# A change to a kernel

A Trainium2 kernel in raw Bass. Each change is traced through the code before it is run; then its result is given, and at the end why.

## The inputs

From the reference program:

~~~python
D_MODEL = 1024
BATCH = 1
SEQ = 1024
DEPTH = 1
DEC_BATCH = 8
DEC_SEQ = 1
PAST_LEN = 2048
PAGE_SIZE = 128
HEAD_DIM = 64
N_HEADS_SB = 8
SB_WIDTH = N_HEADS_SB * HEAD_DIM
SB_BLOCK = 128
SB_BIAS_INIT = -6.0
DIL_CONFIGS = ((128, 1), (512, 4), (2048, 16))
N_DIL_GROUPS = len(DIL_CONFIGS)
HEADS_PER_GROUP = 4
DIL_GROUP_WIDTH = HEADS_PER_GROUP * HEAD_DIM
DIL_WIDTH = N_DIL_GROUPS * DIL_GROUP_WIDTH
IN_SPLITS = (SB_WIDTH,) * 3 + (DIL_WIDTH,) * 3 + (D_MODEL,) * 2
IN_WIDTH = sum(IN_SPLITS)
ROPE_THETA = 10000.0
RMS_EPS = 1e-6
N_EXPERTS = 64
N_EXPERT_GROUPS = 8
TOPK_GROUPS = 4
TOP_K = 8
D_EXPERT = 256
D_SHARED = 256
ROUTED_SCALE = 2.5
MOE_BLOCK_PROMPT = 128
MOE_BLOCK_SAMPLE = 8
kernel_name = 'hybrid_stickbreak_dilated_moe_step'
F32 = jnp.float32
_drawn_inputs = setup_inputs
def setup_inputs(seed: int = 0) -> dict:
    key = jax.random.key(seed)
    ks = iter(jax.random.split(key, 32))
    def nrm(shape, scale=1.0):
        return jax.random.normal(next(ks), shape, jnp.float32) * scale
    def gain(shape):
        return 1.0 + nrm(shape, 0.02)
    n_pages = PAST_LEN // PAGE_SIZE
    n_used = DEC_BATCH * n_pages
    n_pool = n_used + max(1, n_used // 4)
    inp = {}
    inp['x_prompt'] = nrm((BATCH, SEQ, D_MODEL))
    inp['x_sample'] = nrm((DEC_BATCH, DEC_SEQ, D_MODEL))
    inp['cache_sb_kv'] = nrm((DEPTH, n_pool, PAGE_SIZE, 2, N_HEADS_SB, HEAD_DIM))
    inp['page_table'] = jax.random.permutation(next(ks), n_pool)[:n_used].reshape(DEC_BATCH, n_pages).astype(jnp.int32)
    for g, (win, _) in enumerate(DIL_CONFIGS):
        inp['cache_win%d_kv' % g] = nrm((DEPTH, DEC_BATCH, min(win, PAST_LEN), 2, HEADS_PER_GROUP, HEAD_DIM))
    inp['norm1_g'] = gain((DEPTH, D_MODEL))
    inp['w_in'] = nrm((DEPTH, D_MODEL, IN_WIDTH), D_MODEL ** -0.5)
    inp['qn_g'] = gain((DEPTH, HEAD_DIM))
    inp['kn_g'] = gain((DEPTH, HEAD_DIM))
    inp['sb_bias'] = SB_BIAS_INIT + nrm((DEPTH, N_HEADS_SB), 0.1)
    inp['w_br_a'] = nrm((DEPTH, SB_WIDTH, D_MODEL), SB_WIDTH ** -0.5)
    inp['w_br_b'] = nrm((DEPTH, DIL_GROUP_WIDTH, D_MODEL), DIL_GROUP_WIDTH ** -0.5)
    inp['w_out'] = nrm((DEPTH, D_MODEL, D_MODEL), D_MODEL ** -0.5)
    inp['norm2_g'] = gain((DEPTH, D_MODEL))
    inp['w_router'] = nrm((DEPTH, D_MODEL, N_EXPERTS), D_MODEL ** -0.5)
    inp['router_bias'] = nrm((DEPTH, N_EXPERTS), 0.01)
    inp['w_e_gate'] = nrm((DEPTH, N_EXPERTS, D_MODEL, D_EXPERT), D_MODEL ** -0.5)
    inp['w_e_up'] = nrm((DEPTH, N_EXPERTS, D_MODEL, D_EXPERT), D_MODEL ** -0.5)
    inp['w_e_down'] = nrm((DEPTH, N_EXPERTS, D_EXPERT, D_MODEL), D_EXPERT ** -0.5)
    inp['w_s_gate'] = nrm((DEPTH, D_MODEL, D_SHARED), D_MODEL ** -0.5)
    inp['w_s_up'] = nrm((DEPTH, D_MODEL, D_SHARED), D_MODEL ** -0.5)
    inp['w_s_down'] = nrm((DEPTH, D_SHARED, D_MODEL), D_SHARED ** -0.5)
    return inp
def setup_inputs(seed=0):
    import zlib
    import numpy as np
    out = dict(_drawn_inputs(seed))
    spreads = {}
    factors = {'qn_g': 3.554, 'kn_g': 3.178}
    for name, (base, spread) in spreads.items():
        noise = np.random.default_rng([zlib.crc32(name.encode()), seed]).standard_normal(out[name].shape)
        drawn = base * np.exp(spread * noise) if base else spread * noise
        out[name] = __import__('jax').numpy.asarray(drawn.astype(out[name].dtype))
    for name, factor in factors.items():
        out[name] = (out[name] * factor).astype(out[name].dtype)
    return out
~~~

## The kernel

This version passes the check below. Parts that the changes do not touch are left out, as marked.

~~~python
import math
from contextlib import ExitStack
import numpy as np
import concourse.bass as bass
from concourse import mybir
ALU = mybir.AluOpType
ACT = mybir.ActivationFunctionType
F32 = mybir.dt.float32
F32R = mybir.dt.float32r
I32 = mybir.dt.int32
AX_X = mybir.AxisListType.X
P = 128
D = 1024
S = 1024
NS = 8
T = S + NS
NT = S // P + 1
# ... lines 18 to 20 left out
HD = 64
SBH = 8
SBW = SBH * HD
WIN = (128, 512, 2048)
DIL = (1, 4, 16)
NG = 3
GH = 4
GW = GH * HD
DW = NG * GW
KC = D // P
E = 64
# ... lines 32 to 35 left out
DE = 256
BLK = 160
QT = 4
TURN = 2
NBLK = -(-((T * TOPK + E * (BLK - 1)) // BLK) // TURN) * TURN
# ... lines 41 to 45 left out
ORDER = (0, 1, 2, 6, 7, 3, 4, 5)
def plan_projection():
    items = []
# ... lines 49 to 55 left out
def build(nc, a, o):
    (y_prompt, y_sample, sb_prompt, sb_sample, win0_p, win0_s, win1_p, win1_s, win2_p, win2_s) = o
    win_p, win_s = (win0_p, win1_p, win2_p), (win0_s, win1_s, win2_s)
    caches = (a["cache_win0_kv"], a["cache_win1_kv"], a["cache_win2_kv"])
# ... lines 60 to 75 left out
    with ExitStack() as ctx:
        sb = lambda name, shape, dt=F32: ctx.enter_context(nc.sbuf_tensor(name, shape, dt))
# ... lines 78 to 84 left out
        expert_row = sb("expert_row", [1, NBLK + 1], I32)
# ... lines 86 to 102 left out
def phase_project(nc, a, o, sc, ident, turned):
    (y_prompt, y_sample, sb_prompt, sb_sample, win0_p, win0_s, win1_p, win1_s, win2_p, win2_s) = o
    win_p, win_s = (win0_p, win1_p, win2_p), (win0_s, win1_s, win2_s)
    items = plan_projection()
    NI = len(items)
    NSTAGE = 4
    w_view = a["w_in"][0].rearrange("(p c) n -> p c n", c=KC)
    NK = len(ORDER)
    RING = 9
    GP = 4
# ... lines 113 to 120 stand in the diff
        sb = lambda name, shape, dt=F32: ctx.enter_context(nc.sbuf_tensor(name, shape, dt))
        sem = sc["semaphore"]
# ... lines 123 to 157 left out
        w_in = [sem(f"w_in{i}") for i in range(KC)]
        w_hi_ready = sem("w_hi_ready")
        w_lo_pool = sem("w_lo_pool")
        w_lo_dve = sem("w_lo_dve")
# ... lines 162 to 178 left out
        normed = sem("normed")
# ... lines 180 to 187 left out
        n_normed = [sum(x["normed"] for x in items[:i]) for i in range(NI + 1)]
        n_turned = [sum(x["turned"] for x in items[:i]) for i in range(NI + 1)]
        def width_of(u):
            return 512 if ORDER[u // KC] < 7 else 256
# ... lines 192 to 203 stand in the diff
            return wring[:, u % RING, 0, :width_of(u)]
        def w_lo(u):
            return wring[:, u % RING, 1, :width_of(u)]
        def stores(i):
# ... lines 208 to 215 left out
            if n >= 3:
                for half in range(items[i]["w"] // GW):
                    part, g = divmod(2 * (n - 3) + half, NG)
# ... lines 219 to 231 left out
        with nc.Block() as block:
# ... lines 233 to 290 left out
            def _(pool):
                pool.memset(eps[:, :], EPS).then_inc(eps_set, 1)
                def low_w(u):
                    pool.wait_ge(w_hi_ready, u + 1)
                    pool.tensor_tensor(w_lo(u), w_raw(u), w_hi(u).bitcast(F32), ALU.subtract).then_inc(w_lo_pool, 1)
                for u in range(KC):
# ... lines 297 to 304 stand in the diff
                    m = rows_of(t)
# ... lines 306 to 309 left out
                    pool.tensor_tensor(sqr[:m, :], s_, s_, ALU.mult).then_inc(sqr_ready, 1)
# ... lines 311 to 394 left out
            def _(dve):
# ... lines 396 to 438 left out
                def low_w(u):
                    dve.wait_ge(w_hi_ready, u + 1)
                    dve.tensor_tensor(w_lo(u), w_raw(u), w_hi(u).bitcast(F32), ALU.subtract).then_inc(w_lo_dve, 1)
                def score_keys(n):
# ... lines 443 to 451 left out
                    dve.tensor_reduce(s_z[:, s, c * GP:(c + 1) * GP, :].rearrange("p a h -> p (a h)"),
                                      prod.rearrange("p a (h d) -> p (a h) d", d=HD), AX_X, ALU.add).then_inc(s_score_ready, 1)
# ... lines 454 to 458 left out
                chain(dve.tensor_scalar(qkgain[:, 0, :], qkgain[:, 0, :], HD ** -0.5, None, ALU.mult))
                scale_x(2)
                for i in range(NI):
                    k, t = divmod(i, NT)
                    if i + 1 < NT:
# ... lines 464 to 476 stand in the diff
                    m = rows_of(t)
# ... lines 478 to 521 left out
def phase_stick(nc, a, o, sc, ident, turned, oT):
    QC = 512
    R = 2
    RZ = 3
    items = []
    for hp in range(SBH // 2):
        for c in range(S // QC):
            top = (c + 1) * QC // P - 1
            for kb in range(top, -1, -1):
                off = max(0, kb * P - c * QC)
# ... lines 532 to 537 stand in the diff
    NVB = 4
    L = 5
# ... lines 540 to 542 left out
    HH = SBH // 2
    HW = HH * HD
# ... lines 545 to 550 left out
    with ExitStack() as ctx:
        sb = lambda name, shape, dt=F32: ctx.enter_context(nc.sbuf_tensor(name, shape, dt))
        sem = sc["semaphore"]
        v = sb("v_rows", [P, S // P, SBW])
        bias = sb("bias", [P, SBH])
        ntri = sb("ntri", [P, P])
        nones = sb("nones", [P, P])
        before = sb("before", [P, P])
# ... lines 559 to 567 stand in the diff
        s_soft = sb("s_soft", [P, 2, NPAGES + 2, SBH])
        s_span = sb("s_span", [P, 2, NPAGES + NPAGES // 2, SBH])
# ... lines 570 to 575 left out
        pZ = ctx.enter_context(nc.psum_tensor("pZ", [P, RZ, 2, QC], F32))
        pO = ctx.enter_context(nc.psum_tensor("pO", [P, QC], F32))
        pS = ctx.enter_context(nc.psum_tensor("pS", [P, 512], F32))
# ... lines 579 to 582 left out
        v_in = sem("p_v_in")
# ... lines 584 to 586 left out
        ln_ready = sem("p_ln_ready")
# ... lines 588 to 593 stand in the diff
        pv_done = sem("p_pv_done")
# ... lines 595 to 597 left out
        vs_in = [sem(f"s_v_in{i}") for i in range(NVB)]
# ... lines 599 to 614 left out
        with nc.Block() as block:
# ... lines 616 to 632 left out
            def _(dve):
# ... lines 634 to 639 left out
                for i in range(-1, TICKS):
                    j = i - 1
                    if 0 <= j < NI:
                        off, h = items[j]["off"], 2 * items[j]["hp"]
                        dve.wait_ge(ln_ready, j + 1)
                        if j >= R:
                            dve.wait_ge(sums_ready, j - R + 1)
                            dve.wait_ge(later_ready, j - R + 1)
                        for par in range(2):
# ... lines 649 to 654 stand in the diff
                        dve.wait_ge(pv_done, j + 1)
                        dve.tensor_copy(oT[:, it["hp"], it["c"] * QC:(it["c"] + 1) * QC], pO[:, :]).then_inc(out_copied, 1)
                    j = i + 1
                    if j < NI:
                        off, h = items[j]["off"], 2 * items[j]["hp"]
# ... lines 660 to 700 left out
            def _(pool):
# ... lines 702 to 709 left out
                for i in range(TICKS):
                    if i < NI:
                        it = items[i]
                        off, prev = it["off"], it["prev"]
                        pool.wait_ge(soft_ready, i + 1)
                        if it["diag"]:
                            d = soft[:, i % R, :, off:off + P]
                            pool.tensor_tensor(d, d, before[:, :].unsqueeze(1).broadcast_to([P, 2, P]), ALU.mult).then_inc(soft_masked, 1)
# ... lines 718 to 725 stand in the diff
                        if prev < QC:
                            pool.wait_ge(later_ready, i)
                            last = pool.tensor_tensor(dst[:, :, prev:], old[:, :, prev:], s_[:, :, prev:], ALU.add)
                        last.then_inc(later_ready, 1)
                    j = i - 1
                    if 0 <= j < NI and items[j]["diag"]:
                        pool.wait_ge(prob_ready, j + 1)
                        d = prob[:, j % R, :, items[j]["off"]:items[j]["off"] + P]
                        pool.tensor_tensor(d, d, before[:, :].unsqueeze(1).broadcast_to([P, 2, P]), ALU.mult).then_inc(prob_masked, 1)
# ... lines 735 to 749 left out
            def _(act):
# ... lines 751 to 756 stand in the diff
                        off, h = items[j]["off"], 2 * items[j]["hp"]
                        act.wait_ge(sums_ready, j + 1)
                        if j >= R:
                            act.wait_ge(pv_done, j - R + 1)
                        for par in range(2):
                            last = act.activation(prob[:, j % R, par, off:], pZ[:, j % RZ, par, off:], ACT.Exp, bias=bias[:, h + par:h + par + 1])
                        last.then_inc(prob_ready, 1)
                    if 0 <= i < NI:
                        off = items[i]["off"]
                        act.wait_ge(low_ready, i + 1)
                        act.activation(low[:, i % R, :, off:], low[:, i % R, :, off:], ACT.Exp).then_inc(exp_ready, 1)
# ... lines 768 to 777 left out
                    if 0 <= i < NI:
# ... lines 779 to 784 stand in the diff
            @block.tensor
# ... lines 786 to 798 stand in the diff
                        if it["first"] and n:
                            pe.wait_ge(out_copied, n)
                        for par in range(2):
                            last = pe.matmul(pO[64 * par:64 * par + 64, off:], v[:, it["kb"], (2 * it["hp"] + par) * HD:(2 * it["hp"] + par + 1) * HD],
                                             prob[:, j % R, par, off:], start=it["first"], stop=it["last"], skip_group_check=True)
                        last.then_inc(pv_done, 1)
                    j = i + 1
                    if j < NI:
                        it = items[j]
                        if j >= RZ:
                            pe.wait_ge(prob_ready, j - RZ + 1)
# ... lines 810 to 816 left out
                    if 0 <= j < NI:
                        it = items[j]
                        off, prev = it["off"], it["prev"]
                        pe.wait_ge(soft_ready, j + 1)
                        if it["diag"]:
                            pe.wait_ge(soft_masked, n_diag[j + 1])
# ... lines 823 to 832 stand in the diff
                        pe.wait_ge(s_folded, s + 1)
                        for hp in range(SBH // 2):
                            last = pe.matmul(s_cols[:, hp, s:s + 1], s_part[:, s % 2, (hp % 2) * P:(hp % 2 + 1) * P], in_half[:, hp // 2:hp // 2 + 1],
                                             start=True, stop=True, skip_group_check=True)
                        last.then_inc(s_gathered, 1)
                    for c in range(NPC):
                        s = at(i, VALUES[c])
                        if s is not None:
# ... lines 841 to 843 left out
                            pe.wait_ge(vs_in[m % NVB], 16 * GP * (m // NVB + 1))
# ... lines 845 to 861 left out
def phase_windows(nc, a, o, sc, ident, turned, odT):
    STEP = [min(d, S // P) for d in DIL]
    HALF = S // P // 2
    items = []
    for r in range(STEP[2]):
        items.append(dict(g=2, r=r, b=0, nk=1))
    for part in range(2):
# ... lines 869 to 872 left out
    NI = len(items)
    last_item = [max(i for i, it in enumerate(items) if it["g"] == 0 and it["b"] == t) for t in range(NT - 1)] + [NI]
    PW = GW + 2 * GH
    PR = 4
    ER = 3
    NR = NS * NG * GH
    NU = NS * NG
# ... lines 880 to 886 stand in the diff
        v = ap.rearrange("p (l r) -> p r l", r=STEP[it["g"]])
# ... lines 888 to 893 left out
    with ExitStack() as ctx:
        sb = lambda name, shape, dt=F32: ctx.enter_context(nc.sbuf_tensor(name, shape, dt))
        sem = sc["semaphore"]
# ... lines 897 to 908 left out
        part = sb("part", [P, NG, GW])
# ... lines 910 to 913 left out
        vals = sb("v_cache", [P, NS, NG, GW])
# ... lines 915 to 923 left out
        em = sb("em", [P, NS, NG * GH, NS])
        vnew = sb("v_new_part", [NS, NG, GW])
        s_packed = sb("packed_win", [NS, NG, GW + 2 * GH])
        pS = ctx.enter_context(nc.psum_tensor("pS_d", [P, 2, GH // 2, 2 * P], F32))
        pT = ctx.enter_context(nc.psum_tensor("pT_d", [P, GH * 2 * P], F32))
# ... lines 929 to 935 stand in the diff
        comb_in = [sem(f"d_comb_in{i}") for i in range(2)]
        s_ready = sem("d_s_ready")
        s_masked = sem("d_s_masked")
# ... lines 939 to 944 left out
        packed_ready = sem("d_packed_ready")
# ... lines 946 to 954 left out
        vals_in = sem("w_vals_in")
# ... lines 956 to 966 left out
        e_psum = sem("w_e_psum")
# ... lines 968 to 973 stand in the diff
        out_value = [16 * (i // PR + 1) for i in range(NI)]
        with nc.Block() as block:
            @block.sync
            def _(sp):
                def load_sample(s):
                    if s >= 2:
                        sp.wait_ge(z_ready, NG * (s - 1))
                    sp.dma_start(q[:, s % 2, :], sc["samp"][s:s + 1, Q0:Q0 + DW].broadcast_to([P, DW])).then_inc(kq_in[s % 2], 16)
# ... lines 982 to 991 stand in the diff
                load_sample(0)
                for i in range(NI + 3):
                    if i < NI:
# ... lines 995 to 998 left out
                        for k in range(it["nk"]):
                            rows = token_rows(sc["dv"][:, g * GW:(g + 1) * GW], it, it["b"] - it["nk"] + 1 + k)
                            sp.dma_start(v[:, i % 3, k, :], rows).then_inc(v_in[i % 3], 16)
# ... lines 1002 to 1009 left out
                    if j >= 0:
                        it = items[j]
                        sp.wait_ge(packed_ready, j + 1)
# ... lines 1013 to 1020 stand in the diff
                        sp.wait_ge(mde_out, 16)
                        sp.dma_start(mden[:, :, :], sc["mde"].rearrange("(s n) c -> s n c", s=NS)).then_inc(mde_back, 16)
                sp.wait_ge(s_packed_ready, 1)
                for g in range(NG):
                    sp.dma_start(sc["od"][g, S:T, :], s_packed[:, g, :]).then_inc(s_packed_out, 16)
# ... lines 1026 to 1031 stand in the diff
                        g, nk = it["g"], it["nk"]
                        if i >= 0:
                            pe.wait_ge(s_masked, i + 1)
# ... lines 1035 to 1051 left out
                    if 0 <= j < NI:
# ... lines 1053 to 1055 left out
                        if j >= 2:
                            pe.wait_ge(packed_ready, j - 1)
# ... lines 1058 to 1062 left out
                    if i == ZT - 1:
                        pe.wait_ge(z_ready, NU)
                        pe.transpose(pX[:NR, :P], z[:, :], ident[:, :]).then_inc(zt_psum, 1)
                    if i == ZM:
                        pe.wait_ge(se_ready, 1)
# ... lines 1068 to 1082 stand in the diff
                        if t:
                            pe.wait_ge(odT_ready, t)
# ... lines 1085 to 1119 left out
            def _(dve):
# ... lines 1121 to 1134 left out
                for i in range(STEPS):
# ... lines 1136 to 1178 left out
                    if i == VNEW:
                        dve.wait_ge(mde_back, 16)
                        w3 = mden[:, :, 2:3].broadcast_to([NS, NG * GH, HD])
                        chain(dve.tensor_tensor(vnew[:, :, :].rearrange("p g (h d) -> p (g h) d", d=HD),
# ... lines 1183 to 1190 stand in the diff
                        last.then_inc(s_packed_ready, 1)
                    for t in tile_at(i, MIX):
# ... lines 1193 to 1199 left out
                        dve.tensor_tensor(w, w, den[:m, :].unsqueeze(1).broadcast_to([m, NG, GH]), ALU.mult).then_inc(share_ready, 1)
# ... lines 1201 to 1210 left out
            def _(pool):
# ... lines 1212 to 1221 left out
                def mix(t):
# ... lines 1223 to 1226 left out
                    for g in range(NG):
                        pool.tensor_tensor(part[:m, g, :].rearrange("p (h d) -> p h d", d=HD), comb[:m, t % 2, g, :GW].rearrange("p (h d) -> p h d", d=HD),
                                           wg[:m, t % 2, g, :].unsqueeze(2).broadcast_to([m, GH, HD]), ALU.mult).then_inc(part_step, 1)
                    pool.wait_ge(part_step, 4 * t + 3)
                    pool.tensor_tensor(part[:m, 0, :], part[:m, 0, :], part[:m, 1, :], ALU.add).then_inc(part_step, 1)
                    pool.wait_ge(part_step, 4 * t + 4)
# ... lines 1233 to 1238 stand in the diff
                        if t:
# ... lines 1240 to 1242 left out
def phase_gate(nc, a, o, sc, turned, oT, odT):
    caches, win_s = (a["cache_win0_kv"], a["cache_win1_kv"], a["cache_win2_kv"]), (o[5], o[7], o[9])
    NC = T // 3
# ... lines 1246 to 1249 left out
    NI = KC * 3
    NU = 2 * KC
    RW = 3
    PIECES = ((0, 0, KC // 2), (0, KC // 2, KC), (1, 0, KC), (2, 0, KC))
    with ExitStack() as ctx:
        sb = lambda name, shape, dt=F32: ctx.enter_context(nc.sbuf_tensor(name, shape, dt))
        sem = sc["semaphore"]
# ... lines 1257 to 1267 left out
        pG = ctx.enter_context(nc.psum_tensor("pG", [P, 2, 4, 512], F32))
# ... lines 1269 to 1272 left out
        w_in = [sem(f"g_w_in{i}") for i in range(RW)]
# ... lines 1274 to 1408 left out
        sb = lambda name, shape, dt=F32: ctx.enter_context(nc.sbuf_tensor(name, shape, dt))
        sem = sc["semaphore"]
# ... lines 1411 to 1427 left out
        w_in = [sem(f"o_w_in{c}") for c in range(KC)]
# ... lines 1429 to 1439 left out
        y_ready = sem("o_y_ready")
# ... lines 1441 to 1583 left out
def phase_route(nc, a, o, sc, ident, turned, scores, expert_row, slot_info):
    NC = T // 3
    NF = DE // P
# ... lines 1587 to 1590 left out
        sb = lambda name, shape, dt=F32: ctx.enter_context(nc.sbuf_tensor(name, shape, dt))
        sem = sc["semaphore"]
        rbias = sb("rbias", [P, E])
        before = sb("before_r", [P, P])
# ... lines 1595 to 1641 left out
        silu = sb("silu_s", [P, 2, NC])
        up = sb("up_s", [P, 2, NC])
        hid = sb("hid_s", [P, NF, T])
        x12 = turned[:, :, :].rearrange("p a b -> p (a b)")[:, KC * T:KC * T + 4 * D].rearrange("p (n r d) -> p n r d", n=2, d=D)
        x1, x2 = x12[:, 0], x12[:, 1]
        pG = ctx.enter_context(nc.psum_tensor("pG_s", [P, 2, 2, 512], F32))
        pY = pG[:, :, :, :].rearrange("p a b n -> p a (b n)")
        w_in = sem("h_w_in")
# ... lines 1650 to 1652 left out
        silu_ready = sem("h_silu_ready")
        hid_ready = sem("h_hid_ready")
        hid_late = sem("h_hid_late")
        y_ready = sem("h_y_ready")
# ... lines 1657 to 1884 left out
def phase_experts(nc, a, o, sc, ident, expert_row, slot_info):
    U = TURN
    NF = DE // P
    TAIL = BLK - P
# ... lines 1889 to 1894 left out
    w_views = [a[n][0].rearrange("e (p c) f -> e p (c f)", p=P) for n in ("w_e_gate", "w_e_up", "w_e_down")]
    with ExitStack() as ctx:
        sb = lambda name, shape, dt=F32: ctx.enter_context(nc.sbuf_tensor(name, shape, dt))
        sem = sc["semaphore"]
        w = sb("w_e", [P, 2, 3, KC * DE])
# ... lines 1900 to 1907 left out
        rows = sb("rows", [P, 2, D])
# ... lines 1909 to 1911 left out
        xt = sb("xT_tail", [P, 2, KC, TAIL])
        silu = sb("silu_e", [P, DE])
        hid = sb("hid_e", [P, NF, P])
        part = sb("part_tail", [P, 2, NF, P])
# ... lines 1916 to 1921 left out
        pX = ctx.enter_context(nc.psum_tensor("pX", [P, 2, 512], F32))
        pG = ctx.enter_context(nc.psum_tensor("pG_e", [P, 2, DE], F32))
        pW = ctx.enter_context(nc.psum_tensor("pW_e", [P, 2, DE], F32))
# ... lines 1925 to 1929 left out
        w_in = [[sem(f"e_w_in{k}{i}") for i in range(2)] for k in range(3)]
# ... lines 1931 to 1938 left out
        xt_ready = sem("e_xt_ready")
        ghi_ready = sem("e_ghi_ready")
        glo_ready = sem("e_glo_ready")
# ... lines 1942 to 1944 left out
        gut_ready = sem("e_gut_ready")
        silu_ready = sem("e_silu_ready")
        hid_ready = sem("e_hid_ready")
        part_ready = sem("e_part_ready")
# ... lines 1949 to 1953 left out
        y_ready = sem("e_y_ready")
        y_copied = sem("e_y_copied")
        def seen(it, j, back):
            return not isinstance(it, int) or it * U + j >= back
        with nc.Block() as block:
            def load_last(eng):
                assert T * TOPK > 2 * U * BLK
# ... lines 1961 to 1980 stand in the diff
                    r = j % 2
                    if seen(it, j, 2):
                        pool.wait_ge(x_psum, it * (3 * U) + 3 * (j - 1))
                    pool.tensor_copy(index[:, r, :], slot_info[:, bass.ds(it * U + j, 1), 0:2]).then_inc(index_ready, 1)
                    pool.wait_ge(index_ready, it * U + (j + 1))
                    pool.nop(nofuse=True)
                    pool.indirect_dma_start(rows[:, r, :], None, sc["h2"], bass.IndirectOffsetOnAxis(ap=index[:, r, 0:1], axis=0)).then_inc(rows_in[r], 16)
                    pool.indirect_dma_start(tail[:, r, :], None, h2_quarters, bass.IndirectOffsetOnAxis(ap=index[:, r, 1:2], axis=0)).then_inc(rows_in[r], 16)
                def aim(it, j):
                    pool.tensor_copy(target[:, j % 2, :], slot_info[:, bass.ds(it * U + j, 1), :]).then_inc(target_ready, 1)
# ... lines 1991 to 2019 left out
            def _(pe):
                def turn_rows(it, j, q):
# ... lines 2022 to 2031 left out
                    if q < 2:
                        for c in range(4):
                            d0 = (4 * q + c) * P
                            last = pe.transpose(pX[:, q, c * P:(c + 1) * P], rows[:, r, d0:d0 + P], ident[:, :])
                    else:
                        for c in range(JC):
                            last = pe.transpose(pX[:, 0, c * P:(c + 1) * P], tail[:, r, c * P:(c + 1) * P], ident[:, :])
# ... lines 2039 to 2044 stand in the diff
                        pe.wait_ge(hid_ready, it * U + j)
                    n = 0
                    for c in range(KC):
                        for xs, ws in ((xhi, ghi), (xhi, glo), (xlo, ghi)):
                            last = pe.matmul(pG[:, :, :], xs[:, r, c, :], ws[:, r, :, c, :], start=(n == 0), stop=(n == 3 * KC - 1))
                            n += 1
                        if c == KC - 1:
# ... lines 2052 to 2066 stand in the diff
                    if seen(it, j, 1):
                        pe.wait_ge(hlo_ready, it * U + j)
                        pe.wait_ge(hid_t_ready, it * U + j)
                    for f in range(NF):
                        pe.transpose(hT[:, f, :], hid[:, f, :], ident[:, :])
# ... lines 2072 to 2110 left out
            def _(act):
                def gu_high(it, j, k):
                    r = j % 2
                    act.wait_ge(w_in[k][r], it * (U * 8) + 16 * (j // 2 + 1))
                    if seen(it, j, 2):
                        act.wait_ge(gu_ready, it * U + (j - 1))
                    act.activation(ghi[:, r, k, :, :].rearrange("p c f -> p (c f)"), w[:, r, k, :], ACT.Copy).then_inc(ghi_ready, 1)
# ... lines 2118 to 2143 left out
                def put(it, j):
                    act.wait_ge(y_ready, it * U + (j + 1))
# ... lines 2146 to 2148 left out
                    act.activation(y[:, :], pY[:, :], ACT.Copy, scale=scale[:, j % 2, 2:3]).then_inc(y_copied, 1)
                    act.activation(y_tail[:, :], pQ[:, :QW], ACT.Copy, scale=scale[:, j % 2, 3:4]).then_inc(y_copied, 1)
                def body(it, which):
                    for j in range(U):
# ... lines 2153 to 2161 stand in the diff
                        hid_high(it, j)
                for k in range(2):
                    gu_high(0, 0, k)
# ... lines 2165 to 2173 left out
            def _(dve):
# ... lines 2175 to 2178 left out
                def gu_low(it, j, k):
                    r = j % 2
                    dve.wait_ge(ghi_ready, it * (2 * U) + (2 * j + k + 1))
                    if seen(it, j, 2):
                        dve.wait_ge(gu_ready, it * U + (j - 1))
                    dve.tensor_tensor(glo[:, r, k, :, :].rearrange("p c f -> p (c f)"), w[:, r, k, :],
                                      ghi[:, r, k, :, :].rearrange("p c f -> p (c f)").bitcast(F32), ALU.subtract).then_inc(glo_ready, 1)
                def rows_low(it, j, q):
                    r = j % 2
                    dve.wait_ge(xhi_ready, it * (2 * U) + (2 * j + q + 1))
                    if seen(it, j, 2):
                        dve.wait_ge(gu_ready, it * U + (j - 1))
                    dve.tensor_tensor(xlo[:, r, 4 * q:4 * q + 4, :], pX[:, q, :].rearrange("p (c t) -> p c t", t=P),
                                      xhi[:, r, 4 * q:4 * q + 4, :].bitcast(F32), ALU.subtract).then_inc(xlo_ready, 1)
                def take_tail(it, j):
                    r = j % 2
                    dve.wait_ge(x_psum, it * (3 * U) + (3 * j + 3))
                    if seen(it, j, 2):
                        dve.wait_ge(gut_ready, it * U + (j - 1))
                    dve.tensor_copy(xt[:, r, :, :].rearrange("p (q c) t -> p q c t", c=JC),
                                    pX[:, 0, :JC * P].rearrange("p (c q t) -> p q c t", c=JC, q=QT)).then_inc(xt_ready, 1)
                def w_low(it, j):
                    r = j % 2
                    dve.wait_ge(whi_ready, it * U + (j + 1))
                    if seen(it, j, 2):
# ... lines 2204 to 2216 stand in the diff
                    dve.wait_ge(silu_t_ready, it * U + (j + 1))
                    if seen(it, j, 2):
                        dve.wait_ge(y_ready, it * U + (j - 1))
                    dve.tensor_tensor(hlo[:, r, :, :], hT, hhi[:, r, :, :].bitcast(F32), ALU.subtract).then_inc(hlo_ready, 1)
                    dve.tensor_tensor(hid_t[:, r, :, :], silu_t[:, :, :], gT[:, 1], ALU.mult).then_inc(hid_t_ready, 1)
# ... lines 2222 to 2233 stand in the diff
                    gu_low(0, 0, k)
                for q in range(2):
                    rows_low(0, 0, q)
# ... lines 2237 to 2243 left out
    sem = sc["semaphore"]
# ... lines 2245 to 2298 left out
~~~

## The check

Each version is built for the chip and then run in the instruction-level simulator with its race detector on. The run must end, and the outputs must be finite and agree with the reference within bounds. A version can fail by a data race, a semaphore race, a deadlock, NaN or inf, wrong values, a read of memory that it has not written, or a refusal by the build. The simulator fills memory that was never written with NaN and refuses most reads of bytes that still belong to an earlier tile.

## Change 1, to the kernel above

~~~diff
--- before.py
+++ after.py
@@ -113,8 +113,10 @@
     NPC = NPAGES // GP
     NKB = 2
     NCH = NS * NPC
-    CHUNK_AT = {NT * (1 + n // KC) + n % KC: n for n in range(NCH)}
-    FIRST_POOL, AGAIN_POOL = KC, 6 * KC
+    CHUNK_AT = {NT + n: n for n in range(3 * NT)}
+    CHUNK_AT.update({4 * NT + t: 3 * NT + n for n, t in enumerate((0, 2, 4, 6, 7))})
+    assert len(CHUNK_AT) == NCH
+    POOL_LOW = 5
     pool_kv = a["cache_sb_kv"][0].rearrange("n p a h d -> n p a (h d)")
     n_pool = pool_kv.shape[0]
     with ExitStack() as ctx:
@@ -192,12 +194,13 @@
         def rawT(t):
             return raw[:, t % 2, :].rearrange("p (c t) -> p c t", t=P)[:, :, :rows_of(t)]
         def wait_low(eng, u):
-            if u < FIRST_POOL:
-                eng.wait_ge(w_lo_pool, u + 1)
-            elif u < AGAIN_POOL:
-                eng.wait_ge(w_lo_dve, u - FIRST_POOL + 1)
+            k, c = divmod(u, KC)
+            if k == 0:
+                eng.wait_ge(w_lo_pool, c + 1)
+            elif c < POOL_LOW:
+                eng.wait_ge(w_lo_pool, KC + POOL_LOW * (k - 1) + c + 1)
             else:
-                eng.wait_ge(w_lo_pool, FIRST_POOL + u - AGAIN_POOL + 1)
+                eng.wait_ge(w_lo_dve, (KC - POOL_LOW) * (k - 1) + c - POOL_LOW + 1)
         def w_raw(u):
             return wraw[:, u % KC, :width_of(u)]
         def w_hi(u):
@@ -297,8 +300,8 @@
                     low_w(u)
                 for i in range(NI):
                     k, t = divmod(i, NT)
-                    if k < NK - 1 and t == NT - 1 and (k + 1) * KC >= AGAIN_POOL:
-                        for c in range(KC):
+                    if k < NK - 1 and t == NT - 1:
+                        for c in range(POOL_LOW):
                             low_w((k + 1) * KC + c)
                     if not items[i]["normed"]:
                         continue
@@ -464,13 +467,13 @@
                         take_low(i + 1)
                     if i + 3 < NT:
                         scale_x(i + 3)
+                    if k < NK - 1 and t == (NT - 2 if items[i]["normed"] else NT - 1):
+                        for c in range(POOL_LOW, KC):
+                            low_w((k + 1) * KC + c)
                     if items[i]["normed"]:
                         norm(i)
                     if i in CHUNK_AT:
                         score_keys(CHUNK_AT[i])
-                    if t == NT - 1 and KC * (k + 1) < AGAIN_POOL:
-                        for c in range(KC):
-                            low_w((k + 1) * KC + c)
             @block.tensor
             def _(pe):
                 def turn_h(t):
@@ -532,6 +535,7 @@
                 items.append(dict(hp=hp, c=c, kb=kb, off=off, first=kb == top, last=kb == 0, diag=kb * P >= c * QC,
                                   prev=min(QC, off + P) if kb * P >= c * QC else 0))
     NI = len(items)
+    n_kept = [sum(not x["last"] for x in items[:i]) for i in range(NI + 1)]
     n_diag = [sum(x["diag"] for x in items[:i]) for i in range(NI + 1)]
     GP = 4
     NPC = NPAGES // GP
@@ -559,9 +563,12 @@
         low = sb("low", [P, R, 2, QC])
         soft = sb("soft", [P, R, 2, QC])
         later = sb("later", [P, 2, 2, QC])
+        later_hi = sb("later_hi", [P, 2, 2, QC], F32R)
+        later_lo = sb("later_lo", [P, 2, 2, QC], F32R)
+        nones_r = sb("nones_r", [P, P], F32R)
         prob = sb("prob", [P, R, 2, QC])
         spare = turned[:, 8:, :].rearrange("p a b -> p (a b)")
-        vbuf = sb("vbuf", [P, NVB, GP, SBW])
+        vbuf = spare[:, 2 * HW:2 * HW + NVB * GP * SBW].rearrange("p (n j d) -> p n j d", n=NVB, d=SBW)
         pages = sb("pages2", [1, NS * NPAGES], I32)
         s_z = sb("s_z", [P, NS, NPAGES, SBH])
         s_low = sb("s_low", [P, NPAGES, SBH])
@@ -588,6 +595,9 @@
         soft_ready = sem("p_soft_ready")
         soft_masked = sem("p_soft_masked")
         later_ready = sem("p_later_ready")
+        later_hi_ready = sem("p_later_hi_ready")
+        later_lo_ready = sem("p_later_lo_ready")
+        nones_ready = sem("p_nones_ready")
         sums_ready = sem("p_sums_ready")
         prob_ready = sem("p_prob_ready")
         prob_masked = sem("p_prob_masked")
@@ -649,6 +659,14 @@
                             last = dve.scalar_tensor_tensor(soft[:, j % R, par, off:], pZ[:, j % RZ, par, off:], bias[:, h + par:h + par + 1],
                                                             low[:, j % R, par, off:], ALU.add, ALU.max)
                         last.then_inc(soft_ready, 1)
+                    j = i - 2
+                    if 0 <= j < NI and not items[j]["last"]:
+                        off, kk = items[j]["off"], items[j]["kb"] % 2
+                        dve.wait_ge(later_hi_ready, n_kept[j + 1])
+                        if j:
+                            dve.wait_ge(sums_ready, j)
+                        dve.tensor_tensor(later_lo[:, kk, :, off:], later[:, kk, :, off:], later_hi[:, kk, :, off:].bitcast(F32),
+                                          ALU.subtract).then_inc(later_lo_ready, 1)
                     j = i - 3
                     if 0 <= j < NI and items[j]["last"]:
                         it = items[j]
@@ -718,8 +736,8 @@
                             pool.wait_ge(soft_masked, n_diag[i + 1])
                         kk = it["kb"] % 2
                         dst, old, s_ = later[:, kk], later[:, 1 - kk], soft[:, i % R]
-                        if i:
-                            pool.wait_ge(sums_ready, i)
+                        if i >= 2:
+                            pool.wait_ge(later_lo_ready, n_kept[i - 1])
                         last = None
                         if prev > off:
                             last = pool.tensor_copy(dst[:, :, off:prev], s_[:, :, off:prev])
@@ -751,6 +769,7 @@
                 act.wait_ge(consts_in, 64)
                 act.preload_act_table_set("natural_log_exp_and_others")
                 act.wait_ge(s_zeros_set, 3)
+                act.activation(nones_r[:, :], nones[:, :], ACT.Copy).then_inc(nones_ready, 1)
                 for i in range(-1, TICKS):
                     j = i - 2
                     if 0 <= j < NI:
@@ -779,6 +798,13 @@
                         off = items[i]["off"]
                         act.wait_ge(exp_ready, i + 1)
                         act.activation(low[:, i % R, :, off:], low[:, i % R, :, off:], ACT.Ln, bias=1.0).then_inc(ln_ready, 1)
+                    j = i - 1
+                    if 0 <= j < NI and not items[j]["last"]:
+                        off, kk = items[j]["off"], items[j]["kb"] % 2
+                        act.wait_ge(later_ready, j + 1)
+                        if j:
+                            act.wait_ge(sums_ready, j)
+                        act.activation(later_hi[:, kk, :, off:], later[:, kk, :, off:], ACT.Copy).then_inc(later_hi_ready, 1)
                     if s is not None:
                         act.wait_ge(s_exp_ready, s + 1)
                         act.activation(s_low[:, :, :], s_low[:, :, :], ACT.Ln, bias=1.0).then_inc(s_ln_ready, 1)
@@ -786,13 +812,15 @@
             def _(pe):
                 pe.wait_ge(consts_in, 64)
                 pe.wait_ge(s_zeros_set, 5)
-                pe.wait_ge(v_in, 16)
+                pe.wait_ge(nones_ready, 1)
                 for i in range(-1, TICKS):
                     j = i - 3
                     if 0 <= j < NI:
                         it = items[j]
                         off = it["off"]
                         pe.wait_ge(prob_ready, j + 1)
+                        if j == 0:
+                            pe.wait_ge(v_in, 16)
                         if it["diag"]:
                             pe.wait_ge(prob_masked, n_diag[j + 1])
                         n = it["hp"] * (S // QC) + it["c"]
@@ -823,10 +851,11 @@
                         for par in range(2):
                             last = pe.matmul(pZ[:, j % RZ, par, off:], ntri[:, :], soft[:, j % R, par, off:], start=False, stop=True, skip_group_check=True)
                         if not it["first"] and prev < QC:
-                            pe.wait_ge(later_ready, j)
-                            for par in range(2):
-                                last = pe.matmul(pZ[:, j % RZ, par, prev:], nones[:, :], later[:, 1 - it["kb"] % 2, par, prev:],
-                                                 start=False, stop=True, skip_group_check=True)
+                            pe.wait_ge(later_lo_ready, n_kept[j])
+                            for part in (later_hi, later_lo):
+                                for par in range(2):
+                                    last = pe.matmul(pZ[:, j % RZ, par, prev:], nones_r[:, :], part[:, 1 - it["kb"] % 2, par, prev:],
+                                                     start=False, stop=True, skip_group_check=True)
                         last.then_inc(sums_ready, 1)
                     s = at(i, GATHER)
                     if s is not None:
@@ -880,7 +909,7 @@
     caches = (a["cache_win0_kv"], a["cache_win1_kv"], a["cache_win2_kv"])
     Q0, K0, V0 = 3 * SBW, 3 * SBW + DW, 3 * SBW + 2 * DW
     units_at = lambda i: [u for u in range(NU) if 1 + u * 2 // 3 == i]
-    ZNEW, ZT, ZE, ZM, EM, VNEW, SPV, PACK = 2, 18, 19, 20, 21, 24, 26, 28
+    ZNEW, ZT, ZE, ZM, EM, SPV, VNEW, PACK, SPV2, PACK2 = 2, 18, 19, 20, 21, 22, 23, 23, 24, 25
     WEIGH, MIX, TURN_M = 6, 7, 9
     STEPS = NI + TURN_M + 3
     def tokens(ap, it, first_block, blocks):
@@ -929,7 +958,6 @@
         pO = ctx.enter_context(nc.psum_tensor("pO_d", [P, 2, 512], F32))
         pM = ctx.enter_context(nc.psum_tensor("pM_d", [P, 512], F32))
         pX = ctx.enter_context(nc.psum_tensor("pX_win", [P, 512], F32))
-        pV = pS[:, :, :, :].rearrange("p a b n -> p a (b n)")
         consts_in = sem("d_consts_in")
         v_in = [sem(f"d_v_in{i}") for i in range(3)]
         packed_out = [sem(f"d_packed_out{i}") for i in range(PR)]
@@ -968,6 +996,7 @@
         em_zero = sem("w_em_zero")
         em_ready = sem("w_em_ready")
         spv_done = sem("w_pv_done")
+        s_packed_part = sem("w_packed_part")
         s_packed_ready = sem("w_packed_ready")
         s_packed_out = sem("w_packed_out")
         v_value = [16 * sum(items[j]["nk"] for j in range(i % 3, i + 1, 3)) for i in range(NI)]
@@ -982,10 +1011,6 @@
                     for g in range(NG):
                         rows = caches[g][0, s].rearrange("(p r) a h d -> p r (a h d)", r=DIL[g])[:, 0, :]
                         sp.dma_start(keys[:, s % 2, g * GW:(g + 1) * GW], rows[:, :GW]).then_inc(kq_in[s % 2], 16)
-                def load_vals(s):
-                    for g in range(NG):
-                        rows = caches[g][0, s].rearrange("(p r) a h d -> p r (a h d)", r=DIL[g])[:, 0, :]
-                        sp.dma_start(vals[:, s, g, :], rows[:, GW:]).then_inc(vals_in, 16)
                 sp.dma_start(pairs[:, :], a["pairs"]).then_inc(consts_in, 16)
                 sp.dma_start(band[:, :], a["band"]).then_inc(consts_in, 16)
                 sp.dma_start(new[:, :], sc["samp"][:, Q0:]).then_inc(new_in, 16)
@@ -1013,8 +1038,6 @@
                         sp.dma_start(token_rows(sc["od"][it["g"], :S, :], it, it["b"]), packed[:, j % PR, :]).then_inc(packed_out[j % PR], 16)
                     if i >= 3 and i % 2 == 1 and 2 + (i - 3) // 2 < NS:
                         load_sample(2 + (i - 3) // 2)
-                    if 4 <= i < 4 + NS:
-                        load_vals(i - 4)
                     if i == VNEW - 2:
                         sp.wait_ge(mde_ready, 1)
                         sp.dma_start(sc["mde"], mde[:, :]).then_inc(mde_out, 16)
@@ -1026,6 +1049,14 @@
                 sp.wait_ge(s_packed_out, 16 * NG)
             @block.tensor
             def _(pe):
+                def sample_values(groups):
+                    for g in groups:
+                        for h in range(GH):
+                            for s in range(NS):
+                                last = pe.matmul(pX[:NS, (g % 2) * GW + h * HD:(g % 2) * GW + (h + 1) * HD],
+                                                 em[:, s, g * GH + h, :], vals[:, s, g, h * HD:(h + 1) * HD],
+                                                 start=(s == 0), stop=(s == NS - 1))
+                    last.then_inc(spv_done, 1)
                 for i in range(-1, STEPS):
                     if i + 1 < NI:
                         it = items[i + 1]
@@ -1068,15 +1099,11 @@
                         pe.transpose(pX[:, :NR], zt[:, :P], ident[:NR, :NR]).then_inc(e_psum, 1)
                     if i == SPV:
                         pe.wait_ge(em_ready, 1)
-                        pe.wait_ge(s_masked, NI)
                         pe.wait_ge(vals_in, 16 * NU)
-                        for g in range(NG):
-                            for h in range(GH):
-                                for s in range(NS):
-                                    last = pe.matmul(pV[:NS, g // 2, (g % 2) * GW + h * HD:(g % 2) * GW + (h + 1) * HD],
-                                                     em[:, s, g * GH + h, :], vals[:, s, g, h * HD:(h + 1) * HD],
-                                                     start=(s == 0), stop=(s == NS - 1))
-                        last.then_inc(spv_done, 1)
+                        sample_values((0, 1))
+                    if i == SPV2:
+                        pe.wait_ge(s_packed_part, 1)
+                        sample_values((2,))
                     for t in tile_at(i, TURN_M):
                         m = rows_of(t)
                         pe.wait_ge(mixed_ready, t + 1)
@@ -1183,8 +1210,11 @@
                                                 new[:, 2 * DW:].rearrange("p (n d) -> p n d", d=HD), w3, ALU.mult))
                     if i == PACK:
                         dve.wait_ge(spv_done, 1)
-                        for g in range(NG):
-                            dve.tensor_tensor(s_packed[:, g, :GW], pV[:NS, g // 2, (g % 2) * GW:(g % 2 + 1) * GW], vnew[:, g, :], ALU.add)
+                        dve.tensor_tensor(s_packed[:, 0:2, :GW], pX[:NS, :].rearrange("p (g n) -> p g n", g=2), vnew[:, 0:2, :],
+                                          ALU.add).then_inc(s_packed_part, 1)
+                    if i == PACK2:
+                        dve.wait_ge(spv_done, 2)
+                        dve.tensor_tensor(s_packed[:, 2, :GW], pX[:NS, :GW], vnew[:, 2, :], ALU.add)
                         for k in range(2):
                             last = dve.tensor_copy(s_packed[:, :, GW + k * GH:GW + (k + 1) * GH],
                                                    mden[:, :, k].rearrange("p (g h) -> p g h", h=GH))
@@ -1233,6 +1263,11 @@
                     if t >= 2:
                         pool.wait_ge(mixed_psum, t - 1)
                     pool.tensor_tensor(mixed[:m, t % 2, :], part[:m, 0, :], part[:m, 2, :], ALU.add).then_inc(mixed_ready, 1)
+                for s in range(NS):
+                    pool.wait_ge(packed_ready, s + 1)
+                    for g in range(NG):
+                        rows = caches[g][0, s].rearrange("(p r) a h d -> p r (a h d)", r=DIL[g])[:, 0, :]
+                        pool.dma_start(vals[:, s, g, :], rows[:, GW:]).then_inc(vals_in, 16)
                 load_parts(0)
                 for t in range(NT):
                     if t + 1 < NT:
@@ -1961,20 +1996,31 @@
                 return eng.value_load(expert_row[0:1, NBLK:NBLK + 1], min_val=1, max_val=NBLK // U - 2) + 1
             @block.sync
             def _(sp):
+                def expert(it, j):
+                    return sp.value_load(expert_row[0:1, bass.ds(it * U + j, 1)], min_val=0, max_val=E - 1)
+                def load(e, r, k):
+                    sp.dma_start(w[:, r, k, :], w_views[k][bass.ds(e, 1)].rearrange("e p n -> (e p) n")).then_inc(w_in[k][r], 16)
+                def load_gate_up(it, j):
+                    e = expert(it, j)
+                    if seen(it, j, 2):
+                        sp.wait_ge(gut_ready, it * U + (j - 1))
+                    for k in range(2):
+                        load(e, j % 2, k)
+                def load_down(it, j):
+                    e = expert(it, j)
+                    if seen(it, j, 2):
+                        sp.wait_ge(y_ready, it * U + (j - 1))
+                    load(e, j % 2, 2)
                 def body(it):
                     for j in range(U):
-                        r = j % 2
-                        e = sp.value_load(expert_row[0:1, bass.ds(it * U + j, 1)], min_val=0, max_val=E - 1)
-                        for k in range(3):
-                            if seen(it, j, 2):
-                                if k == 2:
-                                    sp.wait_ge(y_ready, it * U + (j - 1))
-                                else:
-                                    sp.wait_ge(gut_ready, it * U + (j - 1))
-                            sp.dma_start(w[:, r, k, :], w_views[k][bass.ds(e, 1)].rearrange("e p n -> (e p) n")).then_inc(w_in[k][r], 16)
+                        load_gate_up(it, j)
+                        if seen(it, j, 1):
+                            load_down(it, j - 1)
                 body(0)
-                with sp.Fori(1, load_last(sp) + 1) as it:
+                last = load_last(sp)
+                with sp.Fori(1, last + 1) as it:
                     body(it)
+                load_down(last, U - 1)
             @block.gpsimd
             def _(pool):
                 def gather(it, j):
@@ -2039,6 +2085,17 @@
                     last.then_inc(x_psum, 1)
                 def gate_up(it, j, turn_next):
                     r = j % 2
+                    pe.wait_ge(xt_ready, it * U + (j + 1))
+                    if seen(it, j, 1):
+                        pe.wait_ge(part_ready, it * U + j)
+                    for k in range(2):
+                        pe.wait_ge(w_in[k][r], it * (U * 8) + 16 * (j // 2 + 1))
+                    for m in range(KC // QT):
+                        for q in range(QT):
+                            c = m * QT + q
+                            last = pe.matmul(pW[q * TAIL:(q + 1) * TAIL, :, :], xt[:, r, c, :],
+                                             w[:, r, 0:2, c * DE:(c + 1) * DE], start=(m == 0), stop=(m == KC // QT - 1))
+                    last.then_inc(gut_ready, 1)
                     pe.wait_ge(xlo_ready, it * (2 * U) + (2 * j + 2))
                     pe.wait_ge(glo_ready, it * (2 * U) + (2 * j + 2))
                     if seen(it, j, 1):
@@ -2052,15 +2109,6 @@
                             last.then_inc(gu_ready, 1)
                         elif turn_next and c in (1, 3, 5):
                             turn_rows(it, j + 1, c // 2)
-                    pe.wait_ge(xt_ready, it * U + (j + 1))
-                    if seen(it, j, 1):
-                        pe.wait_ge(part_ready, it * U + j)
-                    for m in range(KC // QT):
-                        for q in range(QT):
-                            c = m * QT + q
-                            last = pe.matmul(pW[q * TAIL:(q + 1) * TAIL, :, :], xt[:, r, c, :],
-                                             w[:, r, 0:2, c * DE:(c + 1) * DE], start=(m == 0), stop=(m == KC // QT - 1))
-                    last.then_inc(gut_ready, 1)
                 def turn_hidden(it, j):
                     pe.wait_ge(hid_ready, it * U + (j + 1))
                     pe.wait_ge(part_ready, it * U + (j + 1))
@@ -2153,9 +2201,10 @@
                         if which != "last" or j < U - 1:
                             gu_high(it, j + 1, 0)
                             rows_high(it, j + 1, 0)
-                            gu_high(it, j + 1, 1)
                             rows_high(it, j + 1, 1)
                         gate(it, j)
+                        if which != "last" or j < U - 1:
+                            gu_high(it, j + 1, 1)
                         w_high(it, j)
                         if which != "first" or j > 0:
                             put(it, j - 1)
@@ -2204,13 +2253,13 @@
                         dve.wait_ge(y_ready, it * U + (j - 1))
                     dve.tensor_tensor(wlo[:, r, :], w[:, r, 2, :], whi[:, r, :].bitcast(F32), ALU.subtract).then_inc(wlo_ready, 1)
                 def gate(it, j):
-                    dve.wait_ge(silu_ready, it * U + (j + 1))
                     if seen(it, j, 1):
                         dve.wait_ge(hT_psum, it * U + j)
                     by_half = lambda ap: ap.rearrange("p (q f) -> p f q", f=NF)
-                    dve.tensor_tensor(hid[:, :, :], by_half(silu[:, :]), by_half(pG[:, 1, :]), ALU.mult).then_inc(hid_ready, 1)
                     dve.wait_ge(gut_ready, it * U + (j + 1))
                     dve.tensor_copy(part[:, :, :, :], pW[:, :, :].rearrange("p k (q f) -> p k f q", f=NF)).then_inc(part_ready, 1)
+                    dve.wait_ge(silu_ready, it * U + (j + 1))
+                    dve.tensor_tensor(hid[:, :, :], by_half(silu[:, :]), by_half(pG[:, 1, :]), ALU.mult).then_inc(hid_ready, 1)
                 def hid_low(it, j):
                     r = j % 2
                     dve.wait_ge(hhi_ready, it * U + (j + 1))
@@ -2222,12 +2271,13 @@
                 def body(it, which):
                     for j in range(U):
                         if which != "last" or j < U - 1:
+                            rows_low(it, j + 1, 0)
                             gu_low(it, j + 1, 0)
-                            rows_low(it, j + 1, 0)
-                            gu_low(it, j + 1, 1)
                             rows_low(it, j + 1, 1)
                             take_tail(it, j + 1)
                         gate(it, j)
+                        if which != "last" or j < U - 1:
+                            gu_low(it, j + 1, 1)
                         w_low(it, j)
                         hid_low(it, j)
                 for k in range(2):
~~~

### Trace

1. The diff, in order.
 - Projection: `CHUNK_AT` is rescheduled. `POOL_LOW = 5` splits the `w_lo` producers, and `wait_low` follows the split. Pool does c 0..4 and DVE c 5..7.
 - Stick: `later_hi`/`later_lo`/`nones_r` in F32R, three semaphores and `n_kept` are added. `vbuf` moves into `spare`. Pool now waits on `later_lo_ready`. PE uses two matmul passes, and the `v_in` wait moves.
 - Windows: step numbers change and `pV` goes. The sample values go through `pX` in two groups, and Pool loads `vals`.
 - Experts: SP loads the down weight one block late. In PE's `gate_up` the tail matmuls and `gut_ready` come first. ACT and DVE move `gu_high(j+1,1)` and `gu_low(j+1,1)` behind `gate(j)`. DVE copies `part` before `hid`.

2. `CHUNK_AT`: NT = 9. The first form gives i = 9..35, which is 27 entries. The update adds 36, 38, 40, 42, 43 with n = 27..31. With 8 samples of 4 chunks (page 128, 2048 past tokens), NCH = 32, so the assertion holds.

3. `wait_low` counts. For u = 8 (k=1, c=0) Pool reaches 8+0+1 = 9, its ninth `low_w`. For u = 13, DVE needs 3·0+5-5+1 = 1, its first. For u = 63 (k=7, c=7), DVE needs 18+3 = 21, and it does 3·7 = 21. Pool's last is u = 60: 8+30+4+1 = 43 = 8+35. The counts agree.

4. Can DVE's early `low_w` at t = NT-2 lock? It waits for `w_hi_ready` of u, whose ring slot u % 9 was used by u-9, that is chunk c-1 of the running column. The slot frees only in that column's last tile. DVE therefore waits for PE's tile 8 before `norm` of tile 7. Whether PE or ACT needs tile 7's norm first lies in left-out lines 311 to 394 and the left-out PE body. No printed line shows a cycle.

5. Stick, buffer `later`. Parity alternates across groups too, because a group ends at kb 0 and the next starts at kb 3 or 7. Pool at item i rewrites the buffer of item i-2, and `later_lo_ready >= n_kept[i-1]` covers kept items 0..i-2. DVE's low part itself waits for ACT's high part. A `last` item has no such readers. PE no longer reads `later`, so the removed `sums_ready` wait loses nothing there.

6. Stick, `later_hi`/`later_lo`. Item j writes kk, last read by PE at item j-1 through `1 - it["kb"] % 2`. Both writers wait for `sums_ready >= j`, which is item j-1 finished. PE at item j waits for `n_kept[j]`, items 0..j-1. For j = 1: ACT high(0) runs at tick 1, DVE low(0) at tick 2, PE sums(1) then go, and ACT's prob(1) waits at tick 3. No cycle appears. High plus residual gives the fp32 value closely, and `nones_r` is written by ACT before `nones_ready`.

7. `vbuf` in `spare`: 2·256 + 8192 = 8704 words per partition. Projection turns stick and window q and k; the stick pair fills 8 rows and the window pair 12, so `turned[:, 8:, :]` would hold 12·1024 = 12288 words. It fits. SBUF gains about 16.5 KiB and gives back 32 KiB. The phase order is left out, but `spare` was already being overwritten in this phase.

8. Windows. `pX` is read for the last time before `em_ready`, which PE awaits at step 22. Groups 0 and 1 fill 512 columns, one bank. Each accumulation closes before the next starts; the Trainium skill's PSUM page says a starting matmul clears written-bits and not data, so finished columns survive. Group 2 reuses `pX` only after `s_packed_part`. Pool issues 8·3 loads, raising `vals_in` to 384 = 16·NU. Its waits are on `packed_ready` up to 8, met well before step 22. DVE waits for the second group with `spv_done` 2.

9. Experts, SP counts. In the loop at j = 0, `load_down(it, -1)` uses row it·U-1, slot 1, and y wait it·U-2, which is 0 for it = 1. The trailing `load_down(last, U-1)` supplies the missing load. `w_in[2]` keeps its count per slot.

10. Who reads `w[:, r, 1, :]` for block j, and when may SP overwrite it? The readers are ACT `gu_high(j,1)`, DVE `gu_low(j,1)` and PE's tail matmuls. The overwriting load is block j+2's, behind `sp.wait_ge(gut_ready, it * U + (j - 1))`; with j+2 put in, the value is j+1, block j's tail matmuls. Before the change `gut_ready` followed `pe.wait_ge(glo_ready, it * (2 * U) + (2 * j + 2))`, so both vector reads lay behind it. Now the tail stands in front of that wait.

11. Do the tail's own waits cover it? `xt_ready >= j+1` comes from `take_tail(j)`, which DVE runs after `gu_low(j,0)` but before `gate(j-1)`. `part_ready >= j` comes from the first half of `gate(j-1)`. `gu_low(j,1)` stands after that gate. `w_in` says only that data arrived. With j = 2: `gut_ready` reaches 3 when xt(2) and part(1) exist, and SP starts block 4's load into `w[:, 0, 1]` while DVE still has hid(1) and then `gu_low(2,1)` to do.

12. Is there an indirect cover? SP's intervening `load_down(j)` waits for `y_ready >= j-1`, block j-2's output, which is too old. PE's earlier `turn_hidden(j-1)` waits for `hid_ready` j, still before `gu_low(j,1)` on DVE. Only a PE wait for `hlo_ready >= j` before `gate_up(j)` would cover it, since `hid_low(j-1)` follows `gu_low(j,1)`. PE's body is left out. The printed lines suggest the down product lags: ACT does `put(it, j - 1)` between `gate(j)` and `hid_high(j)`, and `turn_hidden(j)` itself waits for `hlo_ready` j. With that lag nothing orders the read and the DMA write.

13. The other expert orders: DVE `gate(j)` takes `part` first, and PE's tail needs only part(j-1). `gu_low(j+1,1)` comes before PE's main products need it, so no cycle is seen.

14. Weighing: the projection's early `low_w` is a possible lock on unseen lines. The expert load is the stronger finding, since its release lost the `glo_ready` wait while the last vector read moved later. The forecast is a data race on `w[:, r, 1, :]`, with reserve because PE's body order is not printed.

Verdict before the run: it fails with a data race (chance of passing: 36 in 100).

### Result

The version failed with a data race.

~~~text
RaceCondition: Single-core race (core 0)
WRITE(w_e) without proper synchronization with prior op READ(w_e) which is DVE instruction #1271, but this WRITE is only synchronized with DVE instructions through #1270. The current op is SDMA packets on HWDGE queue of SP (qSPDynamicHW) engines 0,1,2,3,4,5,6,7,8,9,10,11,12,13,14,15 (#584 on engine 0).
Prior Instruction I-17417 : DVE TensorTensor wait:S[e_ghi_ready]>=4 out=[dt.float32r@w_gu_lo_set+6144:[[8192, 128], [1, 2048]]] in=[dt.float32@w_e_set+8192:[[12288, 128], [1, 2048]], dt.float32@w_gu_hi_set+6144:[[8192, 128], [1, 2048]]] op=AluOpType.subtract  update:S[e_glo_ready]++1
Current Instruction I-16265 :  SP DMACopy out=[dt.float32@w_e_set+8192:[[12288, 128], [1, 2048]], R64[SP_bcreg0_lo:SP_bcreg0_hi]] in=[dt.float32@in_w_e_up_set:R[SP_tmp_16262][[2048, 128], [1, 2048]], R64[SP_bcreg0_lo:SP_bcreg0_hi]] queue=qSPDynamicHW mode=Copy oob_is_err=True cce_op=AluOpType.bypass single_packet=False ant_dge_precooked=True  update:S[e_w_in11]+=16
~~~

## Trying a fix

Steps 10 to 12 found it. DVE #1271 waits for `e_ghi_ready` 4, so it is block 1's `gu_low(0, 1, 1)`. The SP write is block 3's up load into `w[:, 1, 1, :]`, signalling `e_w_in11`. The load needs block 1's `glo_ready`.

~~~diff
--- before.py
+++ after.py
@@ -2005,4 +2005,5 @@
                     if seen(it, j, 2):
                         sp.wait_ge(gut_ready, it * U + (j - 1))
+                        sp.wait_ge(glo_ready, it * (2 * U) + 2 * (j - 1))
                     for k in range(2):
                         load(e, j % 2, k)
~~~

For block 3 (`it` 1, `j` 1) the new count is 4, reached by `gu_low` of block 1 with `k` 1. That subtraction follows `gu_high` through `ghi_ready`; `gut_ready` still covers the tail matmuls. The awaited work needs only weights loaded earlier, so no cycle shows. Deadlock on left-out lines, or a later fault hidden by the race, remains the risk; a pass is likely. Chance of passing: 87 in 100.

The patched version passed the check.

The detector reports no race in that run, and the new wait does not deadlock in the simulator; the patched version was not run on a chip. It cures the fault. What it gives up is an overlap: the gate load, already covered through `xt_ready`, now also waits for the up subtraction. The remark that "no cycle shows" rested partly on left-out lines. No other printed place needs the same mend.

## Why change 1 failed

A load may overwrite a weight slot only after the last read of that slot on every engine, here PE's tail matmuls and DVE's subtraction. In the passing kernel `gut_ready` came after the main products, so PE's `glo_ready` wait protected both vector reads. A wait for 2(n-1) subtractions before block n's load restores that order. It covers ACT's read too, since `gu_low` waits for `ghi_ready`.

The Trainium skill's architecture overview calls unsynchronised access to one memory a real hazard. A chip could subtract from the wrong expert's weights (not run).

The trace in hindsight. Steps 10 to 12 decided it.

Step 11, "while DVE still has hid(1)", is likely false as an open order: the message orders DVE through the instruction directly before `gu_low`, which fits PE's `hid_ready` wait in `turn_hidden`. Step 12 half corrects this.

Step 12, "Only a PE wait for `hlo_ready >= j`", is false: `glo_ready` >= 2j+2 before the tail covers it, and so would `wlo_ready` >= j, since `w_low(j-1)` also follows `gu_low(j,1)`.

Steps 4, 7 and 12 leaned on left-out lines. The failing result settles step 12's doubt about PE's body: nothing there ordered the read. The patched version keeps step 4's `low_w` placement and passed, so no lock arises there in the simulator.

To carry over. When an instruction that signals a buffer's release is moved ahead of another wait in its engine's order, list every engine's reads of that buffer and check that the waits before the next write still cover the last of them on each engine, through that release or another, above all where one of those reads moves later in the same change.
